# A change to a kernel

A Trainium2 kernel in Tile. Each change is traced through the code before it is run; then its result is given, and at the end why.

## The inputs

From the reference program:

~~~python
D_MODEL = 1024
BATCH = 1
SEQ = 256
DEPTH = 2
N_MEM = 256
MLSTM_HEADS = 4
MLSTM_HEAD_DIM = D_MODEL // 16
MLSTM_WIDTH = MLSTM_HEADS * MLSTM_HEAD_DIM
MLSTM_CHUNK = 64
MLSTM_CONV = 4
CONF_CHANNELS = D_MODEL // 4
CONF_KERNEL = 31
FOX_HEADS = 8
FOX_HEAD_DIM = D_MODEL // 16
FOX_WIDTH = FOX_HEADS * FOX_HEAD_DIM
FOX_BLOCK = 128
MIX_WIDTH = MLSTM_WIDTH + CONF_CHANNELS + FOX_WIDTH
XATTN_HEADS = 4
XATTN_HEAD_DIM = D_MODEL // 8
XATTN_WIDTH = XATTN_HEADS * XATTN_HEAD_DIM
D_FF = ((8 * D_MODEL // 3) + 255) // 256 * 256
N_EXPERTS = 8
TOP_K = 2
EXPERT_FF = D_FF
N_DENSE_LAYERS = (DEPTH + 1) // 2
N_MOE_LAYERS = DEPTH // 2
EPS = 1e-6
IN_SPLITS = (2 * MLSTM_WIDTH, MLSTM_WIDTH, MLSTM_WIDTH, MLSTM_HEADS, MLSTM_HEADS,
             2 * CONF_CHANNELS, FOX_WIDTH, FOX_WIDTH, FOX_WIDTH, FOX_HEADS)
IN_WIDTH = sum(IN_SPLITS)
IN_SPLIT_IDX = tuple(int(i) for i in np.cumsum(IN_SPLITS)[:-1])
kernel_name = "hybrid_mlstm_conformer_fox_moe_block"
~~~

The reference program's inputs, by name, type and shape:

~~~text
x: float32 [1, 256, 1024]
mem: float32 [1, 256, 1024]
norm_mix_w: float32 [2, 1024]
w_in: float32 [2, 1024, 3088]
mlstm_conv_w: float32 [2, 4, 512]
mlstm_conv_b: float32 [2, 512]
mlstm_b_i: float32 [2, 4]
mlstm_b_f: float32 [2, 4]
mlstm_norm_w: float32 [2, 256]
conf_conv_w: float32 [2, 31, 256]
conf_conv_b: float32 [2, 256]
conf_ln_w: float32 [2, 256]
conf_ln_b: float32 [2, 256]
fox_b_f: float32 [2, 8]
w_out: float32 [2, 1024, 1024]
norm_xattn_w: float32 [2, 1024]
norm_mem_w: float32 [2, 1024]
xattn_w_q: float32 [2, 1024, 512]
xattn_w_kv: float32 [2, 1024, 1024]
xattn_w_o: float32 [2, 512, 1024]
norm_ffn_w: float32 [2, 1024]
ffn_w_gate: float32 [1, 1024, 2816]
ffn_w_up: float32 [1, 1024, 2816]
ffn_w_down: float32 [1, 2816, 1024]
router_w: float32 [1, 1024, 8]
moe_w_gate: float32 [1, 8, 1024, 2816]
moe_w_up: float32 [1, 8, 1024, 2816]
moe_w_down: float32 [1, 8, 2816, 1024]
norm_final_w: float32 [1024]
~~~

## The kernel

This version passes the check below. Parts that the changes do not touch are left out, as marked.

~~~python
from contextlib import ExitStack, nullcontext
from itertools import chain, cycle, islice, repeat
import concourse.bass as bass
import concourse.tile as tile
from concourse import mybir
F32 = mybir.dt.float32
F32R = mybir.dt.float32r
BF16 = mybir.dt.bfloat16
I32 = mybir.dt.int32
AF = mybir.ActivationFunctionType
ALU = mybir.AluOpType
AX = mybir.AxisListType
PSUM = bass.MemoryType.PSUM
P = 128
T = 256
NT = T // P
D = 1024
KD = D // P
DEPTH = 2
FF = 2816
NFC = FF // 256
E = 8
EPS = 1e-6
NEG = -1e30
MAGIC = 1597463007.0
NSP = 132
NORMS = {"mix": 90, "xattn": 98, "mem": 106, "ffn": 114}
WOUT = (2, 3, 1, 0)
SEQ = ("ffmffcmf", "mcmmmcm")
TAPS = (4, 2)
# ... lines 31 to 37 stand in the diff
NSHORT = 4
PLACES = (None, 0, 4, 1, 5, 2, 6, 3)
GROUPS = ((0,), (1, 2), (3, 4), (5, 6), (7,))
KEEP = 20
def run(gen):
    for _ in gen:
        pass
def order(pattern, **gens):
    for c in pattern:
        yield from islice(gens[c], 1)
class Norm:
    pass
class Halves:
    def __init__(self, *tiles):
        self.tiles = tiles
    def __getitem__(self, at):
        p, s = at
        h = s.start // 1024
        return self.tiles[h][p, s.start - h * 1024:s.stop - h * 1024]
class Trunk:
# ... lines 58 to 64 stand in the diff
        self.cut = CUT[0]
        self.build()
    def weight_order(self):
        a, o = self.a, []
        rows = lambda w, j: w[j * 256:(j + 1) * 256, :].rearrange("(k p) n -> p k n", p=P)
        xk = lambda l, j: (("xk", l, j), a["xk"][l, j])
        for l in range(DEPTH):
# ... lines 72 to 80 left out
            o += [(("out", l, j), rows(a["w_out"][l], j)) for j in WOUT]
# ... lines 82 to 85 left out
            o += [(("xo", l, j), rows(a["xattn_w_o"][l], j)) for j in range(2)]
            if l == 0:
                o += [xk(l + 1, 0)]
            if l % 2 == 0:
                m = l // 2
                gu = [(("gu", l, fc, k), a["ffn_gu"][m, fc, k]) for fc in range(NFC) for k in range(2)]
                dn = [(("dn", l, fc), rows(a["ffn_w_down"][m], fc)) for fc in range(NFC)]
            else:
                m = l // 2
# ... lines 95 to 101 stand in the diff
                o += dn[:1] + gu[:2]
                dn, gu = dn[1:], gu[2:]
            if l % 2 == 0:
                o += [xk(l + 1, 1)]
        return o
    def expert_gu(self, m, q, fc, hf):
        gu = self.a["moe_gu"]
        if q == 0:
            return gu[m, E - 1, fc, hf]
        return lambda: gu[m, bass.ds(self.ids[PLACES[q]], 1), fc, hf].rearrange("o p n -> p (o n)")
    def expert_dn(self, m, q, fc):
        dn = self.a["moe_w_down"]
        if q == 0:
            return dn[m, E - 1, fc * 256:(fc + 1) * 256, :].rearrange("(k p) n -> p k n", p=P)
        return lambda: dn[m, bass.ds(self.ids[PLACES[q]], 1), fc * 256:(fc + 1) * 256, :].rearrange(
            "o (k p) n -> p (o k) n", p=P)
    def load(self, src):
        src = src() if callable(src) else src
        slot = self.free.pop(0)
        st = slot()
# ... lines 122 to 131 stand in the diff
            for c in range(0, 1024, self.cut):
                s = slice(q * 1024 + c, q * 1024 + c + self.cut)
                with tc.issue_after(self.hold.ins) if self.hold else nullcontext():
                    nc.vector.tensor_tensor(wl[:, s], st[:, s], wh[:, s].bitcast(F32), op=ALU.subtract)
        self.free.append(slot)
        return wh, wl
    def spare(self):
        tile = self.big("wsp", F32, (P, 2048))
        self.free.append(lambda: tile)
        return self.free[-1]
    def stage(self):
        while self.free and self.nload < len(self.order):
            if self.free[0] is self.kept and self.nload >= len(self.order) - KEEP:
                self.free.pop(0)
                continue
            self.loaded.append(self.load(self.order[self.nload][1]))
            self.nload += 1
    def ahead(self, splits):
        while self.nsplit < min(splits, len(self.order)):
            self.stage()
            self.ready[self.order[self.nsplit][0]] = self.halve(*self.loaded.pop(0))
            self.nsplit += 1
        self.stage()
    def w(self, *key):
        assert self.order[self.nused][0] == key, (self.order[self.nused][0], key)
# ... lines 157 to 162 stand in the diff
        const = self.const = pool("const", 1)
        self.wst = pool("wst", STAGES[0])
# ... lines 165 to 171 stand in the diff
        self.nr = pool("nr", 2)
        self.prm = const.tile([P, DEPTH, NSP], F32, name="prm")
        nc.sync.dma_start(self.prm, a["prm"].rearrange("l p n -> p l n"))
        x = self.x = const.tile([P, NT, D], F32, name="x")
        for i in range(NT):
            nc.sync.dma_start(x[:, i, :], a["x"][0, i * P:(i + 1) * P, :])
        self.onesb = const.tile([P, P], BF16, name="onesb")
        nc.gpsimd.memset(self.onesb, 1.0)
        self.warm(WARM[0])
        with tc.tile_pool(name="mid", bufs=1) as self.md, tc.tile_pool(name="wkb", bufs=2) as self.wb:
            with tc.tile_pool(name="tmp", bufs=1) as tmp:
# ... lines 183 to 186 left out
                self.ident = const.tile([P, P], F32, name="ident")
                nc.vector.tensor_scalar(self.ident, jf, 0.0, None, op0=ALU.is_equal)
                self.identb = self.md.tile([P, P], BF16, name="identb")
                nc.vector.tensor_copy(self.identb, self.ident)
# ... lines 191 to 196 left out
                self.ones = const.tile([P, P], F32, name="ones")
                nc.vector.memset(self.ones, 1.0)
# ... lines 199 to 207 left out
                nc.vector.scalar_tensor_tensor(s2, sf, 0.0, s1, op0=ALU.is_equal, op1=ALU.add)
# ... lines 209 to 212 left out
                self.slots = const.tile([P, P], BF16, name="slots")
                nc.vector.tensor_copy(self.slots, sl)
# ... lines 215 to 218 left out
                self.before = const.tile([P, E, E], F32, name="before")
# ... lines 220 to 222 left out
            with tc.manual_schedule(engines={mybir.EngineType.Activation, mybir.EngineType.DVE}):
# ... lines 224 to 226 left out
                for i, b in blocks:
                    self.turn(self.norm, x[:, i, :], i, b)
                self.warm(WARM[1])
                self.ahead(1)
                for q in blocks[2:]:
                    square(*q)
                self.diagonals(self.norm)
                self.ahead(2)
            for l in range(DEPTH):
                self.mixer(l)
                self.xattn(l)
# ... lines 238 to 246 stand in the diff
            self.moe(0, 1)
    def warm(self, n):
        if n:
            ps = self.psum(name="wm")
            for _ in range(n):
                self.nc.tensor.matmul(ps[:, 0:P], self.onesb, self.onesb, start=True, stop=True)
    def paced(self):
        return self.tc.issue_after(self.mark.ins) if self.mark is not None else nullcontext()
    def urgent(self):
        return self.tc.high_priority(URGENT)
    def weave(self, main, fill, gap):
        main, fill = iter(main), iter(fill)
        while True:
            with self.urgent():
                if next(main, None) is None:
                    return
            t = 0.0
            while t < gap:
                c = next(fill, None)
                if c is None:
                    break
                t += c
    def psum(self, shape=(P, 512), name="ps"):
        return self.ps.tile(list(shape), F32, name=name, tag="ps")
    def big(self, name, dt=F32R, shape=(P, KD, T)):
        return self.t8.tile(list(shape), dt, name=name, tag="t8")
    def m4(self, name, shape):
        return self.md.tile(list(shape), F32, name=name, tag="m4", bufs=5)
    def m2(self, name, shape, dt=F32):
        return self.md.tile(list(shape), dt, name=name, tag="m2", bufs=6)
    def b2(self, name, shape, dt=F32):
        return self.wb.tile(list(shape), dt, name=name, tag="b2", bufs=6)
    def b1(self, name, shape, dt=F32):
        return self.wb.tile(list(shape), dt, name=name, tag="b1", bufs=6)
    def pick(self, h):
        return self.sel[:, h:h + 1].to_broadcast([P, P])
    def mm3(self, out, lh, ll, rh, rl, start, stop):
        nc = self.nc
        nc.tensor.matmul(out, ll, rh, start=start, stop=False)
        nc.tensor.matmul(out, lh, rl, start=False, stop=False)
        nc.tensor.matmul(out, lh, rh, start=False, stop=stop)
    def split(self, hi, lo, src, scale=None):
        self.split_hi(hi, src, scale)
        self.split_lo(hi, lo, src, scale)
    def split_hi(self, hi, src, scale=1.0):
        return self.nc.scalar.activation(hi, src, AF.Copy, scale=1.0 if scale is None else scale)
    def split_lo(self, hi, lo, src, scale=None):
        if scale is None:
            self.nc.vector.tensor_tensor(lo, src, hi.bitcast(F32), op=ALU.subtract)
        else:
            self.nc.vector.scalar_tensor_tensor(lo, src, scale, hi.bitcast(F32), op0=ALU.mult, op1=ALU.subtract)
# ... lines 298 to 305 left out
        for _ in range(3):
# ... lines 307 to 312 left out
        self.nc.scalar.activation(junk, src, AF.Square, scale=1.0 / 32, accum_out=ss)
# ... lines 314 to 323 left out
    def turn(self, n, src, i, b):
        nc = self.nc
        ps = self.psum((P, 4, P), "hnt")
        for k in range(4):
            nc.tensor.transpose(ps[:, k, :], src[:, b * 512 + k * P:b * 512 + (k + 1) * P], self.ident)
        parts = [(slice(None), b * 4 + k, slice(i * P, (i + 1) * P)) for k in range(4)]
        for k, o in enumerate(parts):
            self.turned = self.split_hi(n.h[0][o], ps[:, k, :], n.w[:, o[1]:o[1] + 1])
        for k, o in enumerate(parts):
            self.split_lo(n.h[0][o], n.h[1][o], ps[:, k, :], n.w[:, o[1]:o[1] + 1])
# ... lines 334 to 339 left out
    def diagonals(self, n):
        n.dg = [self.nr.tile([P, P], F32, name="ndg") for _ in range(NT)]
        for i, dg in enumerate(n.dg):
            self.nc.vector.tensor_scalar(dg, self.ident, self.columns(n)[:, i:i + 1], None, op0=ALU.mult)
        return n.dg
    def rows(self, n):
        if n.row is None:
            ps = self.psum(name="nrow")
            n.row = n.keep.tile([P, T], F32, name="nrow")
            for i, dg in enumerate(n.dg or self.diagonals(n)):
                self.nc.tensor.matmul(ps[:, i * P:(i + 1) * P], self.ones, dg, start=True, stop=True)
            self.nc.scalar.activation(n.row, ps[:, 0:T], AF.Copy)
        return n.row
    def both(self, n):
# ... lines 354 to 382 left out
    def scaled(self, n, dst, j, sc=None):
        def post(ps):
            o = dst[:, 2 * j:2 * j + 2, :]
            if sc is None:
                self.mark = self.nc.vector.tensor_tensor(o, ps, self.both(n), op=ALU.mult)
            else:
                self.mark = self.nc.vector.scalar_tensor_tensor(o, ps, sc, self.both(n), op0=ALU.mult, op1=ALU.mult)
# ... lines 390 to 394 left out
    def fm(self, key, hT, post):
        wh, wl = self.w(*key)
        ps = self.psum((P, 2, T), "fm")
        for b in range(2):
            for k in range(KD):
                fs = slice((b * KD + k) * P, (b * KD + k + 1) * P)
# ... lines 401 to 405 left out
    def tm(self, keys, hT, post):
        ps = [self.psum(name="tm") for _ in range(NT)]
        for hf in range(2):
            wh, wl = self.w(*keys[hf])
            for i in range(NT):
                ts = slice(i * P, (i + 1) * P)
                for k in range(4):
                    c = hf * 4 + k
                    fs = slice(k * 512, (k + 1) * 512)
# ... lines 415 to 420 left out
        ps = [[self.psum(name="pr") for _ in range(2)] for _ in range(NT)]
        nk = len(keys)
        def part(i, j, w):
            ts = slice(i * P, (i + 1) * P)
            for n in range(2):
                for k in range(2):
                    c = chunks[j] + k
                    fs = slice(k * 1024 + n * 512, k * 1024 + (n + 1) * 512)
                    self.mm3(ps[i][n], cT[0][:, c, ts], cT[1][:, c, ts], w[0][:, fs], w[1][:, fs],
                             j == 0 and k == 0, j == nk - 1 and k == 1)
                    yield 0.65
                if j == nk - 1:
                    self.flush(norm)
                    self.residual(i, n, ps[i][n], norm)
# ... lines 435 to 443 left out
        xs = self.x[:, i, n * 512:(n + 1) * 512]
# ... lines 445 to 464 left out
        nc.scalar.activation(lf, lf, AF.Exp, scale=-1.0)
# ... lines 466 to 479 left out
        for dst, src, n, f in ((self.ahl, ar, 12, 1.0), (self.nhl, mr, 4, -1.0)):
# ... lines 481 to 490 left out
        ps = self.psum(name="gc")
# ... lines 492 to 498 left out
        st = {}
# ... lines 500 to 520 left out
        def turn(h):
            pe, n = st[h]
            pt = self.psum(name="pt")
            for b in range(n // P):
                nc.tensor.transpose(pt[:, b * P:(b + 1) * P], pe[:, b * P:(b + 1) * P], self.ident)
            pT = self.b2("pT", (P, n))
            nc.scalar.activation(pT, pt[:, 0:n], AF.Copy)
            st[h] = pT
# ... lines 529 to 541 left out
        po, made = {}, {}
# ... lines 543 to 604 left out
        dg = [self.b1("dg", (P, P)) for _ in range(NT)]
# ... lines 606 to 684 left out
        prm = self.prm[:, l, :]
# ... lines 686 to 692 left out
        norm = self.norm
# ... lines 694 to 701 left out
            def post(ps):
                ag = self.b2("ag", (P, 2, T))
                nc.vector.tensor_tensor(ag, ps, self.both(norm), op=ALU.mult)
                sg = self.b1("sg", (P, T))
                nc.scalar.activation(sg, ag[:, 1, :], AF.Tanh, scale=0.5)
                nc.vector.scalar_tensor_tensor(u[:, j, 30:], sg, 1.0, ag[:, 0, :], op0=ALU.add, op1=ALU.mult)
            return post
        def conv(j):
            def post(ps):
                for b in range(2):
                    c = 2 * j + b
                    pad = self.b1("pad", (P, 3 + T))
                    nc.gpsimd.memset(pad[:, 0:3], 0.0)
                    nc.vector.tensor_tensor(pad[:, 3:], ps[:, b, :], self.rows(norm), op=ALU.mult)
                    cv = self.b1("cv", (P, T))
                    nc.vector.tensor_scalar(cv, pad[:, 3:], mw[:, c, 3:4], mb[:, c:c + 1], op0=ALU.mult, op1=ALU.add)
                    for t in range(3):
                        nc.vector.scalar_tensor_tensor(cv, pad[:, t:t + T], mw[:, c, t:t + 1], cv,
                                                       op0=ALU.mult, op1=ALU.add)
                    th = self.b1("th", (P, T))
                    nc.scalar.activation(th, cv, AF.Tanh, scale=0.5)
                    nc.vector.scalar_tensor_tensor(qk[:, c, :], th, 1.0, cv, op0=ALU.add, op1=ALU.mult)
# ... lines 724 to 749 left out
        nc.vector.tensor_scalar(hcol, self.columns(norm), 0.5, None, op0=ALU.mult)
# ... lines 751 to 764 left out
        self.norm = self.begin("xattn", l)
# ... lines 766 to 768 left out
        mid = self.xk(l, 0) if l == 0 else iter(())
        run(taps)
        norm = self.conf_norm(cat, hc, lw, lb)
        self.weave(order(SEQ[0], f=attn, m=heads, c=norm), mid, 0.8)
        run(mid)
        self.weave(order(SEQ[1], c=norm, m=heads), islice(wout, 16), 0.8)
        run(wout)
    def xattn(self, l):
# ... lines 777 to 780 left out
        norm = self.norm
# ... lines 782 to 799 left out
        steps = self.attend(4, scores, values, 4)
# ... lines 801 to 808 left out
        self.norm = self.begin("ffn", l)
# ... lines 810 to 814 left out
    def dense(self, j, l):
        nc = self.nc
        self.router = self.router_weights(0)
        norm = self.norm
# ... lines 819 to 822 left out
        self.norm = after = self.begin("mix", l + 1)
        ps = [[self.psum(name="fd") for _ in range(2)] for _ in range(NT)]
        def down(fc, hh, hl):
            wh, wl = self.w("dn", l, fc)
            for i in range(NT):
                ts = slice(i * P, (i + 1) * P)
                for n in range(2):
                    for k in range(2):
                        fs = slice(k * 1024 + n * 512, k * 1024 + (n + 1) * 512)
                        self.mm3(ps[i][n], hh[:, k, ts], hl[:, k, ts], wh[:, fs], wl[:, fs],
                                 fc == 0 and k == 0, fc == NFC - 1 and k == 1)
                    if fc == NFC - 1:
                        self.flush(after)
                        self.residual(i, n, ps[i][n], after)
        todo = []
        for fc in range(NFC):
            hid = [self.b2(f"hid{s}", (P, 2, T), F32R) for s in "hl"]
            for k in range(2):
                def post(gu):
                    g = self.m2("g", (P, 2, T))
                    nc.vector.tensor_tensor(g, gu, self.both(norm), op=ALU.mult)
                    s = self.b1("fs", (P, T))
                    nc.scalar.activation(s, g[:, 0, :], AF.Silu)
                    nc.vector.tensor_tensor(s, s, g[:, 1, :], op=ALU.mult)
                    self.split(hid[0][:, k, :], hid[1][:, k, :], s)
# ... lines 848 to 858 left out
    def route(self, hT, fill):
# ... lines 860 to 870 left out
        g1, g2 = [self.wb.tile([P, 256], F32, name="es")[:, 0:NT * E * E].rearrange("p (i e f) -> p i e f", i=NT, e=E)
                  for _ in range(2)]
# ... lines 873 to 890 left out
        pos = md.tile([P, NT, E], F32, name="pos")
# ... lines 892 to 894 left out
    def sort(self, pos, gates, pp):
# ... lines 896 to 899 left out
        space = lambda n: self.wb.tile([P, 256], F32, name="es")[:, 0:n * F * F]
# ... lines 901 to 936 left out
        self.ids = [nc.values_load(ids[0:1, r:r + 1], engines=[mybir.EngineType.SP], min_val=0, max_val=F - 1)
                    for r in range(F)]
        return *out, cap, mxi
    def moe(self, j, l):
        tc, nc, a, md, wb, sm = self.tc, self.nc, self.a, self.md, self.wb, self.sm
        hm = [md.tile([P, NT, D], F32R, name=f"hm{s}") for s in "hl"]
        norm = self.norm
        twice = md.tile([P, 2, C], BF16, name="twice")
        eye = md.tile([P, C], F32, name="eye")
        xs = md.tile([P, 2 * KD * C], F32R, name="xs")
        def halves(i, n):
            s = slice(n * 512, (n + 1) * 512)
            self.split(hm[0][:, i, s], hm[1][:, i, s], self.x[:, i, s])
        with tc.manual_schedule(engines={mybir.EngineType.DVE}), self.urgent():
            self.flush(norm)
            halves(0, 0)
            halves(0, 1)
            halves(1, 0)
            lg, pos, sel, pp = self.route(norm.h, lambda: halves(1, 1))
        self.split_ahead = 2
        self.cut = CUT[1]
        rms = norm.keep.tile([P, NT], F32, name="ncol")
        def gather(lists, xg):
            oh = lists[0][0]
            lo = C if lists[0][1] else 0
            w = len(lists) * P - lo
            ohs = oh.rearrange("p i n s -> p i (n s)")
# ... lines 964 to 992 stand in the diff
                if q:
                    q.pop(0)()
        def drain():
            while turns or downs or adds:
                behind()
        def later(step):
            downs.append(step)
            if len(downs) == 1:
                downs.insert(0, lambda: None)
        def evacuate(ps, oh, gate):
            y = []
            po = self.psum(name="eo")
            for i in range(NT):
                nc.tensor.transpose(po[:, i * P:(i + 1) * P], oh[:, i, :].bitcast(F32), self.ident)
            oT = wb.tile([P, T], F32R, name="oT", bufs=1)
            nc.vector.tensor_copy(oT, po[:, 0:T])
            for n in range(2):
                yh = wb.tile([P, 512], F32R, name="yh")
                yl = wb.tile([P, 512], F32R, name="yl")
                self.split(yh, yl, ps[n])
                y.append((yh, yl))
            adds.append(lambda: None)
            for i in range(NT):
                adds.append(lambda i=i: scatter(i, oT, y, gate))
        def scatter(i, oT, y, gate):
            ts = slice(i * P, (i + 1) * P)
            for n in range(2):
                pz = self.psum(name="ez")
                nc.tensor.matmul(pz, oT[:, ts], y[n][1], start=True, stop=False)
# ... lines 1022 to 1028 stand in the diff
                for k in range(2):
                    nc.tensor.transpose(pt[:, k, :], s[:, k * P:(k + 1) * P], self.ident)
                hh = wb.tile([P, 2, P], F32R, name="ehh", bufs=3)
                hl = wb.tile([P, 2, P], F32R, name="ehl", bufs=3)
                self.split(hh, hl, pt)
                later(lambda: down(fc, hh, hl))
            def down(fc, hh, hl):
                wh, wl = dn(fc)
                for n in range(2):
                    for k in range(2):
                        fs = slice(k * 1024 + n * 512, k * 1024 + (n + 1) * 512)
                        self.mm3(ps[n], hh[:, k, :], hl[:, k, :], wh[:, fs], wl[:, fs],
                                 fc == 0 and k == 0, fc == NFC - 1 and k == 1)
                if fc == NFC - 1:
                    evacuate(ps, oh, gate)
            for fc in range(NFC):
                pg = self.psum(name="eg")
                for hf in range(2):
                    wh, wl = gu(fc, hf)
                    for k in range(4):
# ... lines 1049 to 1122 stand in the diff
        nc.vector.tensor_tensor(nm, nm, rms, op=ALU.mult)
        for i in range(NT):
            nc.scalar.activation(gates[:, i, :], lg[:, i, :], AF.Exp, bias=nm[:, i:i + 1], scale=rms[:, i:i + 1])
        nc.vector.tensor_tensor(gates, gates, sel, op=ALU.mult)
        su = md.tile([P, NT], F32, name="esum")
        nc.vector.tensor_reduce(su, gates, axis=AX.X, op=ALU.add)
        nc.vector.reciprocal(su, su)
        nc.vector.tensor_tensor(gates, gates, su[:, :, None].to_broadcast([P, NT, E]), op=ALU.mult)
# ... lines 1131 to 1157 stand in the diff
        fetch = lambda src: self.halve(*self.load(src))
        gus, dns = a["moe_gu"], a["moe_w_down"]
        with tc.If(longest > P):
            with tc.For_i(0, E, 1) as ev:
                pick = sm.tile([P, E], F32, name="pick", bufs=1)
                nc.vector.tensor_scalar(pick, self.slots[:, 0:E], cnt[:, 0:1], None, op0=ALU.is_equal)
                nc.vector.tensor_scalar(cnt, cnt, 1.0, None, op0=ALU.add)
                col = sm.tile([P, 2, NT], F32, name="col", bufs=1)
                tmp = sm.tile([P, NT, E], F32, name="ptmp", bufs=1)
                for s, src in enumerate((pos, gates)):
                    nc.vector.tensor_tensor(tmp, src, pick[:, None, :].to_broadcast([P, NT, E]), op=ALU.mult)
                    nc.vector.tensor_reduce(col[:, s, :], tmp, axis=AX.X, op=ALU.add)
                off = sm.tile([P, 1], F32, name="off", bufs=1)
                nc.vector.tensor_tensor(pick, pick, cap, op=ALU.mult)
                nc.vector.tensor_reduce(off, pick, axis=AX.X, op=ALU.add)
                nc.vector.tensor_scalar(col[:, 0, :], col[:, 0, :], off, None, op0=ALU.subtract)
# ... lines 1174 to 1181 stand in the diff
                       xg, xr, oh[:, :, 0, :], lambda i: col[:, 1, i:i + 1])
                drain()
            self.final()
    def final_weights(self):
# ... lines 1186 to 1199 stand in the diff
            ss = self.nr.tile([P, 2], F32, name="fss")
            for b in range(2):
                self.square(self.x[:, i, b * 512:(b + 1) * 512], ss[:, b:b + 1])
            v = self.nr.tile([P, 1], F32, name="fsv")
            nc.vector.tensor_scalar(v, ss[:, 0:1], ss[:, 1:2], EPS, op0=ALU.add, op1=ALU.add)
            r = self.rsqrt(v, 1)
            for b in range(2):
                s = slice(b * 512, (b + 1) * 512)
                nc.vector.scalar_tensor_tensor(self.o[:, i, s], self.x[:, i, s], r, self.wf[:, s],
                                               op0=ALU.mult, op1=ALU.mult)
                nc.sync.dma_start(self.out[0, i * P:(i + 1) * P, s], self.o[:, i, s])
def trunk(tc, a, out):
    with ExitStack() as ctx:
        Trunk(ctx, tc, a, out)
def pack(inputs):
    import numpy as np
    g = {k: np.asarray(v) for k, v in inputs.items()}
    w = g["w_in"]
    cols = np.split(w, [512, 768, 1024, 1028, 1032, 1544, 2056, 2568, 3080], axis=2)
    m_qk, m_v, m_o, m_i, m_f, c_glu, f_q, f_k, f_v, f_f = cols
    def fm(m):
        L, _, n = m.shape
        return np.ascontiguousarray(m.reshape(L, KD, P, n // 256, 2, P).transpose(0, 3, 2, 4, 1, 5)).reshape(
            L, n // 256, P, 2 * KD * P)
    def tm(m):
        L = m.shape[0]
# ... lines 1226 to 1229 left out
    def chan(m):
        L = m.shape[0]
# ... lines 1232 to 1238 left out
    gates = np.zeros((DEPTH, KD, P, 64), w.dtype)
# ... lines 1240 to 1251 left out
    gu = fm(pair(g["ffn_w_gate"], g["ffn_w_up"], P))
# ... lines 1253 to 1271 left out
~~~

## The check

Each version is built for the chip and then run in the instruction-level simulator with its race detector on. The run must end, and the outputs must be finite and agree with the reference within bounds. A version can fail by a data race, a semaphore race, a deadlock, NaN or inf, wrong values, a read of memory that it has not written, or a refusal by the build. The simulator fills memory that was never written with NaN and refuses most reads of bytes that still belong to an earlier tile. Tile gives a tile its slot at its first write; tiles of one tag take their slots in the order in which the code first writes them, while other ready work may be reordered; a deadlock over slots is found when the kernel is built. The race detector takes semaphore waits and drains, with what follows from them, as order. Queue order serves between TensorE's matmuls and transposes, except in the row-tile case below; on another engine it does not order a compute instruction's write after an earlier compute instruction's read, whatever the distance. It also counts as data races, when nothing orders them, two engines on one PSUM bank and 32-partition quadrant, reads included; two matmuls from different row tiles of one tiling mode into one bank and quadrant; and two Pool instructions in which different Q7 cores both read or both write the same 16 partitions, the cores being counted from each operand's start partition. A wait on an engine's compute instruction covers its earlier compute instructions. Most reads of SBUF or PSUM bytes last written under another tensor's name are refused, padding included.

## Change 1, to the kernel above

~~~diff
--- before.py
+++ after.py
@@ -31,7 +31,7 @@
 LEAD = 1
 CUT = (512, 1024)
 STAGES = (4, 1)
-HALVES = (5, 2)
+HALVES = (5, {"wh": 2, "wl": 1})
 WARM = (40, 72)
 URGENT = 500
 C = 64
@@ -58,7 +58,7 @@
     def __init__(self, ctx, tc, a, out):
         self.ctx, self.tc, self.nc, self.a, self.out = ctx, tc, tc.nc, a, out
         self.order = self.weight_order()
-        self.loaded, self.ready = [], {}
+        self.loaded, self.ready, self.parts, self.due = [], {}, {}, {}
         self.nload = self.nsplit = self.nused = 0
         self.mark = self.hold = self.kept = None
         self.split_ahead = 1
@@ -95,7 +95,7 @@
                 gu = [(("gu", l, q * NFC + fc, k), self.expert_gu(m, q, fc, k))
                       for q in range(E) for fc in range(NFC) for k in range(2)]
                 dn = [(("dn", l, q * NFC + fc), self.expert_dn(m, q, fc)) for q in range(E) for fc in range(NFC)]
-            lead = 3 if l % 2 == 0 else 6
+            lead = 3 if l % 2 == 0 else 4
             o += gu[:lead]
             gu = gu[lead:]
             while gu or dn:
@@ -122,10 +122,11 @@
         dst = st.rearrange("p (a b) -> p a b", b=src.shape[2]) if len(src.shape) == 3 else st
         self.fetched = self.nc.sync.dma_start(dst, src)
         return slot, st
+    def halves(self, name):
+        return Halves(*[next(self.pools[name]).tile([P, 1024], F32R, name=name) for _ in range(2)])
     def halve(self, slot, st):
         nc, tc = self.nc, self.tc
-        pools = [next(self.pools) for _ in range(2)]
-        wh, wl = [Halves(*[p.tile([P, 1024], F32R, name=n) for p in pools]) for n in ("wh", "wl")]
+        wh, wl = self.halves("wh"), self.halves("wl")
         for q in range(2):
             s = slice(q * 1024, (q + 1) * 1024)
             self.halved = nc.scalar.activation(wh[:, s], st[:, s], AF.Copy)
@@ -157,6 +158,55 @@
         self.nused += 1
         self.ahead(self.nused + self.split_ahead)
         return self.ready.pop(key)
+    def post(self, n, where, step):
+        self.due.setdefault((self.nused + n, where), []).append(step)
+    def places(self, *where):
+        for w in where:
+            for step in self.due.pop((self.nused, w), ()):
+                step()
+    def high(self, i, q):
+        if i >= len(self.order) or i < self.nsplit:
+            return
+        if q == 0:
+            self.stage()
+            self.parts[i] = *self.loaded.pop(0), self.halves("wh"), self.halves("wl")
+        _, st, wh, _ = self.parts[i]
+        s = slice(q * 1024, (q + 1) * 1024)
+        self.nc.scalar.activation(wh[:, s], st[:, s], AF.Copy)
+    def low(self, i, q):
+        if i not in self.parts:
+            return
+        slot, st, wh, wl = self.parts[i]
+        s = slice(q * 1024, (q + 1) * 1024)
+        with self.tc.issue_after(self.hold.ins) if self.hold else nullcontext():
+            self.nc.vector.tensor_tensor(wl[:, s], st[:, s], wh[:, s].bitcast(F32), op=ALU.subtract)
+        if q == 1:
+            self.hold = None
+            self.ready[self.order[i][0]] = wh, wl
+            del self.parts[i]
+            self.free.append(slot)
+            self.stage()
+    def slot(self, key, *products):
+        t = self.nused
+        assert self.order[t][0] == key, (self.order[t][0], key)
+        if t + 2 > self.nsplit and t + 1 not in self.parts and t + 1 < len(self.order) and self.order[t + 1][0] not in self.ready:
+            self.high(t + 1, 0)
+            self.high(t + 1, 1)
+        self.places("act")
+        self.high(t + 2, 0)
+        self.low(t + 1, 0)
+        self.places("dve mid", "act mid")
+        self.high(t + 2, 1)
+        self.low(t + 1, 1)
+        w = self.ready.pop(key)
+        products[0](*w)
+        self.places("pe mid")
+        products[1](*w)
+        self.places("pe")
+        self.nused += 1
+    def rest(self):
+        self.places("act", "dve mid", "act mid", "pe mid", "pe")
+        self.nused += 1
     def build(self):
         tc, nc, ctx, a = self.tc, self.nc, self.ctx, self.a
         pool = lambda name, bufs, **k: ctx.enter_context(tc.tile_pool(name=name, bufs=bufs, **k))
@@ -165,7 +215,7 @@
         slot = lambda p: lambda: p.tile([P, 2048], F32, name="wst")
         self.free = [slot(self.wst)] * STAGES[0]
         self.wp = pool("wp", HALVES[0])
-        self.pools = repeat(self.wp)
+        self.pools = {n: repeat(self.wp) for n in ("wh", "wl")}
         self.ps = pool("ps", 8, space=PSUM)
         self.sm = pool("sm", 4)
         self.t8 = pool("t8", 6)
@@ -238,9 +288,11 @@
                 if l % 2 == 0:
                     self.dense(l // 2, l)
         with tc.tile_pool(name="emid", bufs=1) as self.md, tc.tile_pool(name="ewkb", bufs=2) as self.wb, \
-                tc.tile_pool(name="wst2", bufs=STAGES[1]) as wst2, tc.tile_pool(name="wp2", bufs=HALVES[1]) as wp2:
+                tc.tile_pool(name="wst2", bufs=STAGES[1]) as wst2, ExitStack() as more:
             self.free += [slot(wst2)] * STAGES[1]
-            self.pools = cycle([self.wp] * HALVES[0] + [wp2] * HALVES[1])
+            for n, k in HALVES[1].items():
+                p = more.enter_context(tc.tile_pool(name=f"{n}2", bufs=k))
+                self.pools[n] = cycle([self.wp] * HALVES[0] + [p] * k)
             self.xg = [self.big("xg", shape=(P, 2 * KD * P)) for _ in range(2)]
             self.spare()
             self.kept = self.spare()
@@ -964,29 +1016,44 @@
             xg = [t.rearrange("p (k s t) -> p k s t", s=2, t=C) if short else t.rearrange("p (s k t) -> p k s t", s=2, t=P)
                   for t, (_, short) in zip(xg, lists)]
             xr = wb.tile([P, len(lists)], F32, name=f"xr{len(lists)}")
+            at = [slice(m * P + (C if short else 0), (m + 1) * P) for m, (_, short) in enumerate(lists)]
+            ps = {}
+            def products(k):
+                ps[k] = self.psum(name="xg")
+                for s in range(2):
+                    for i in range(NT):
+                        nc.tensor.matmul(ps[k][:, lo:lo + w], hm[1 - s][:, i, k * P:(k + 1) * P], ohs[:, i, lo:lo + w],
+                                         start=s == 0 and i == 0, stop=s == 1 and i == NT - 1)
+            def highs(k):
+                for t, c in zip(xg, at):
+                    self.split_hi(t[:, k, 0], ps[k][:, c], norm.w[:, k:k + 1])
+            def lows(k):
+                for t, c in zip(xg, at):
+                    self.split_lo(t[:, k, 0], t[:, k, 1], ps[k][:, c], norm.w[:, k:k + 1])
+            def scales():
+                ps["r"] = self.psum(name="xr")
+                for m in range(len(lists)):
+                    for i in range(NT):
+                        nc.tensor.matmul(ps["r"][:, m:m + 1], oh[:, i, m, :].bitcast(F32), rms[:, i:i + 1],
+                                         start=i == 0, stop=i == NT - 1)
+            def keep_scales():
+                nc.vector.tensor_copy(xr, ps["r"][:, 0:len(lists)])
             def steps():
                 for k in range(KD):
-                    ks = slice(k * P, (k + 1) * P)
-                    ps = self.psum(name="xg")
-                    for s in range(2):
-                        for i in range(NT):
-                            nc.tensor.matmul(ps[:, lo:lo + w], hm[1 - s][:, i, ks], ohs[:, i, lo:lo + w],
-                                             start=s == 0 and i == 0, stop=s == 1 and i == NT - 1)
-                    at = [slice(m * P + (C if short else 0), (m + 1) * P) for m, (_, short) in enumerate(lists)]
-                    for t, c in zip(xg, at):
-                        self.split_hi(t[:, k, 0], ps[:, c], norm.w[:, k:k + 1])
-                    for t, c in zip(xg, at):
-                        self.split_lo(t[:, k, 0], t[:, k, 1], ps[:, c], norm.w[:, k:k + 1])
-                    if k % 2:
-                        yield 1.0
-                ps = self.psum(name="xr")
-                for m in range(len(lists)):
-                    for i in range(NT):
-                        nc.tensor.matmul(ps[:, m:m + 1], oh[:, i, m, :].bitcast(F32), rms[:, i:i + 1],
-                                         start=i == 0, stop=i == NT - 1)
-                nc.vector.tensor_copy(xr, ps[:, 0:len(lists)])
-                yield 1.0
-            return xg, xr, steps()
+                    products(k)
+                    highs(k)
+                    lows(k)
+                    yield
+                scales()
+                keep_scales()
+            def spread(n):
+                for k in range(KD):
+                    self.post(n + k, "pe", lambda k=k: products(k))
+                    self.post(n + k + 1, "act mid", lambda k=k: highs(k))
+                    self.post(n + k + 2, "dve mid", lambda k=k: lows(k))
+                self.post(n + KD, "pe", scales)
+                self.post(n + KD + 1, "dve mid", keep_scales)
+            return xg, xr, steps, spread
         turns, downs, adds = [], [], []
         def behind():
             for q in (turns, downs, adds):
@@ -1022,7 +1089,7 @@
                 nc.tensor.matmul(pz, oT[:, ts], y[n][0], start=False, stop=True)
                 xs = self.x[:, i, n * 512:(n + 1) * 512]
                 nc.vector.scalar_tensor_tensor(xs, pz, gate(i), xs, op0=ALU.mult, op1=ALU.add)
-        def expert(gu, dn, x, xr, oh, gate, at=lambda fc: None, pre=()):
+        def expert(gu, dn, x, xr, oh, gate):
             ps = [self.psum(name="ed") for _ in range(2)]
             def turn(fc, s):
                 pt = self.psum((P, 2, P), "et")
@@ -1049,74 +1116,135 @@
                         c = hf * 4 + k
                         fs = slice(k * 512, (k + 1) * 512)
                         self.mm3(pg, x[:, c, 0], x[:, c, 1], wh[:, fs], wl[:, fs], c == 0, c == KD - 1)
-                if fc == 0:
-                    run(pre)
                 s = wb.tile([P, 256], F32, name="es")
                 nc.scalar.activation(s, pg[:, 0:256], AF.Silu, scale=xr)
                 nc.vector.scalar_tensor_tensor(s, pg[:, 256:512], xr, s, op0=ALU.mult, op1=ALU.mult)
                 behind()
                 turns.append(lambda fc=fc, s=s: turn(fc, s))
-                at(fc)
-        def short(gu, dn, x, xr, oh, gate, at):
-            ps = [self.psum(name="ed") for _ in range(2)]
+        pending = []
+        def long(x, xr):
+            def part(pg, hf, k, wh, wl):
+                c = hf * 4 + k
+                fs = slice(k * 512, (k + 1) * 512)
+                self.mm3(pg, x[:, c, 0], x[:, c, 1], wh[:, fs], wl[:, fs], c == 0, c == KD - 1)
+            def chain(pg):
+                s = wb.tile([P, 256], F32, name="es")
+                h = [wb.tile([P, 2, P], F32R, name=f"eh{p}", bufs=3) for p in "hl"]
+                pt = self.psum((P, 2, P), "et")
+                def turn():
+                    for k in range(2):
+                        nc.tensor.transpose(pt[:, k, :], s[:, k * P:(k + 1) * P], self.ident)
+                self.post(1, "act", lambda: nc.scalar.activation(s, pg[:, 0:256], AF.Silu, scale=xr))
+                self.post(1, "dve mid", lambda: nc.vector.scalar_tensor_tensor(
+                    s, pg[:, 256:512], xr, s, op0=ALU.mult, op1=ALU.mult))
+                self.post(1, "pe", turn)
+                self.post(2, "act", lambda: self.split_hi(h[0], pt))
+                self.post(2, "dve mid", lambda: self.split_lo(*h, pt))
+                return h
+            def down(ps, h, n, k, start, stop, wh, wl):
+                fs = slice(k * 1024 + n * 512, k * 1024 + (n + 1) * 512)
+                self.mm3(ps[n], h[0][:, k, :], h[1][:, k, :], wh[:, fs], wl[:, fs], start, stop)
+            return part, chain, down
+        def short(x, xr):
             both = x.rearrange("p k s t -> p k (s t)")
             comb = wb.tile([P, C], F32, name="comb")
             nc.vector.tensor_scalar(comb, eye, xr, None, op0=ALU.mult)
-            def turn(fc, g):
+            def part(pg, hf, k, wh, wl):
+                c = hf * 4 + k
+                fs = slice(k * 512, (k + 1) * 512)
+                for w in (wl, wh):
+                    nc.tensor.matmul(pg, both[:, c], w[:, fs], start=c == 0 and w is wl, stop=c == KD - 1 and w is wh)
+            def chain(pg):
+                g = wb.tile([P, 512], F32, name="eg", bufs=1)
+                s = wb.tile([P, 256], F32, name="es")[:, 0:2 * C].rearrange("p (k t) -> p k t", t=C)
+                h = wb.tile([P, 2, P], F32R, name="ehh", bufs=3)
+                hs = h.rearrange("p k (s t) -> p k s t", t=C)
                 pt = self.psum((P, 4, C), "et")
-                for b in range(4):
-                    nc.tensor.matmul(pt[:, b, :], g[:, b * P:(b + 1) * P], comb, start=True, stop=True)
-                s = wb.tile([P, 256], F32, name="es")[:, 0:2 * C].rearrange("p (k t) -> p k t", t=C)
-                nc.scalar.activation(s, pt[:, 0:2, :], AF.Silu)
-                nc.vector.tensor_tensor(s, s, pt[:, 2:4, :], op=ALU.mult)
-                h = wb.tile([P, 2, P], F32R, name="ehh", bufs=3).rearrange("p k (s t) -> p k s t", t=C)
-                self.split(h[:, :, 0, :], h[:, :, 1, :], s)
-                later(lambda: down(fc, h))
-            def down(fc, h):
-                wh, wl = dn(fc)
-                for n in range(2):
-                    for k in range(2):
-                        fs = slice(k * 1024 + n * 512, k * 1024 + (n + 1) * 512)
-                        for w in (wl, wh):
-                            nc.tensor.matmul(ps[n], h[:, k].rearrange("p s t -> p (s t)"), w[:, fs], start=fc == 0 and k == 0 and w is wl,
-                                             stop=fc == NFC - 1 and k == 1 and w is wh)
-                if fc == NFC - 1:
-                    evacuate(ps, oh, gate)
+                def turn():
+                    for b in range(4):
+                        nc.tensor.matmul(pt[:, b, :], g[:, b * P:(b + 1) * P], comb, start=True, stop=True)
+                self.post(1, "act", lambda: nc.scalar.activation(g, pg, AF.Copy))
+                self.post(1, "pe mid", turn)
+                self.post(2, "act", lambda: nc.scalar.activation(s, pt[:, 0:2, :], AF.Silu))
+                self.post(2, "dve mid", lambda: nc.vector.tensor_tensor(s, s, pt[:, 2:4, :], op=ALU.mult))
+                self.post(2, "act mid", lambda: self.split_hi(hs[:, :, 0, :], s))
+                self.post(3, "dve mid", lambda: self.split_lo(hs[:, :, 0, :], hs[:, :, 1, :], s))
+                return h
+            def down(ps, h, n, k, start, stop, wh, wl):
+                fs = slice(k * 1024 + n * 512, k * 1024 + (n + 1) * 512)
+                for w in (wl, wh):
+                    nc.tensor.matmul(ps[n], h[:, k], w[:, fs], start=start and w is wl, stop=stop and w is wh)
+            return part, chain, down
+        def leave(ps, oh, gate):
+            y = [[wb.tile([P, 512], F32R, name=f"y{p}") for p in "hl"] for _ in range(2)]
+            po = self.psum(name="eo")
+            oT = wb.tile([P, T], F32R, name="oT", bufs=1)
+            def rows():
+                for i in range(NT):
+                    nc.tensor.transpose(po[:, i * P:(i + 1) * P], oh[:, i, :].bitcast(F32), self.ident)
+            def scatter(pz, i, n):
+                for v in y[n][::-1]:
+                    nc.tensor.matmul(pz, oT[:, i * P:(i + 1) * P], v, start=v is y[n][1], stop=v is y[n][0])
+            def add(pz, i, n):
+                xs = self.x[:, i, n * 512:(n + 1) * 512]
+                nc.vector.scalar_tensor_tensor(xs, pz, gate(i), xs, op0=ALU.mult, op1=ALU.add)
+            rows()
+            for n in range(2):
+                self.post(1 + n, "act", lambda n=n: self.split_hi(y[n][0], ps[n]))
+                self.post(1 + n, "dve mid", lambda n=n: self.split_lo(*y[n], ps[n]))
+            self.post(1, "dve mid", lambda: nc.vector.tensor_copy(oT, po[:, 0:T]))
+            for n in range(2):
+                for i in range(NT):
+                    pz = self.psum(name="ez")
+                    self.post(2 + 2 * n + i, "pe", lambda pz=pz, i=i, n=n: scatter(pz, i, n))
+                    self.post(3 + 2 * n + i, "dve mid", lambda pz=pz, i=i, n=n: add(pz, i, n))
+        def expert_slots(q, kind, x, xr, oh, gate, at):
+            ps = [self.psum(name="ed") for _ in range(2)]
+            part, chain, down = kind(x, xr)
             for fc in range(NFC):
                 pg = self.psum(name="eg")
                 for hf in range(2):
-                    wh, wl = gu(fc, hf)
-                    for k in range(4):
-                        c = hf * 4 + k
-                        fs = slice(k * 512, (k + 1) * 512)
-                        for w in (wl, wh):
-                            nc.tensor.matmul(pg, both[:, c], w[:, fs], start=c == 0 and w is wl,
-                                             stop=c == KD - 1 and w is wh)
-                g = wb.tile([P, 512], F32, name="eg", bufs=1)
-                nc.scalar.activation(g, pg, AF.Copy)
-                behind()
-                turns.append(lambda fc=fc, g=g: turn(fc, g))
+                    self.slot(("gu", l, q * NFC + fc, hf), *[
+                        lambda wh, wl, k=k: [part(pg, hf, j, wh, wl) for j in (k, k + 1)] for k in (0, 2)])
+                h = chain(pg)
+                def downs(fc=fc, h=h):
+                    steps = [lambda wh, wl, n=n: [
+                        down(ps, h, n, k, fc == 0 and k == 0, fc == NFC - 1 and k == 1, wh, wl) for k in range(2)]
+                        for n in range(2)]
+                    self.slot(("dn", l, q * NFC + fc), *steps)
+                    if fc == NFC - 1:
+                        leave(ps, oh, gate)
                 at(fc)
+                if pending:
+                    pending.pop(0)()
+                pending.append(downs)
         groups = {}
-        lists = (pos, None)
-        def prepare(n):
+        def lists_of(n):
             places = GROUPS[n]
             oh = wb.tile([P, NT, len(places), P], F32R, name="oh")
             which = [(oh, q % 2 == 1) for q in places]
-            for i in range(NT):
-                for m, q in enumerate(places):
-                    p = pos[:, i, E - 1:E] if q == 0 else by[0][:, i, PLACES[q]:PLACES[q] + 1]
-                    src = twice.rearrange("p s t -> p (s t)") if which[m][1] else self.slots
-                    at = nc.vector.tensor_scalar(oh[:, i, m, :], src, p, None, op0=ALU.is_equal)
-            if n == 0:
-                self.hold = at
-            xg, xr, steps = gather(which, [self.xg[q // 2 % 2] if q % 2 == 0 else xs for q in places])
+            def mark(i, m, q):
+                p = pos[:, i, E - 1:E] if q == 0 else by[0][:, i, PLACES[q]:PLACES[q] + 1]
+                src = twice.rearrange("p s t -> p (s t)") if which[m][1] else self.slots
+                return nc.vector.tensor_scalar(oh[:, i, m, :], src, p, None, op0=ALU.is_equal)
+            marks = [lambda i=i, m=m, q=q: mark(i, m, q) for i in range(NT) for m, q in enumerate(places)]
+            xg, xr, steps, spread = gather(which, [self.xg[q // 2 % 2] if q % 2 == 0 else xs for q in places])
             groups[n] = oh, xg, xr
-            return steps
+            return marks, steps, spread
+        def prepare():
+            marks, steps, _ = lists_of(0)
+            for m in marks:
+                self.hold = m()
+            return steps()
+        def spread(n):
+            marks, _, rest = lists_of(n)
+            for i, m in enumerate(marks):
+                self.post(1 + i, "dve mid", m)
+            rest(1 + len(marks))
         with self.urgent():
-            first = prepare(0)
+            first = prepare()
             self.columns(norm, rms)
-            run(islice(first, KD // 2))
+            run(first)
         nm = md.tile([P, NT], F32, name="emax")
         nc.vector.tensor_reduce(nm, lg, axis=AX.X, op=ALU.max, negate=True)
         gates = md.tile([P, NT, E], F32, name="gates")
@@ -1131,27 +1259,22 @@
         *by, cap, mxi = self.sort(pos, gates, pp)
         nc.vector.tensor_copy(twice, self.slots[:, None, 0:C].to_broadcast([P, 2, C]))
         nc.vector.tensor_tensor(eye, self.ident[:, 0:C], self.ident[:, C:P], op=ALU.add)
-        for n, places in enumerate(GROUPS):
-            oh, xg, xr = groups.pop(n)
-            for m, q in enumerate(places):
-                steps = iter(())
-                def at(fc):
-                    nonlocal steps
-                    self.hold = None
-                    if q == E - 1 and fc == NFC - 3:
-                        self.final_weights()
-                    if m == len(places) - 1 and fc == 3 and n + 1 < len(GROUPS):
-                        steps = prepare(n + 1)
-                    next(steps, None)
-                gu = lambda fc, hf, q=q: self.w("gu", l, q * NFC + fc, hf)
-                dn = lambda fc, q=q: self.w("dn", l, q * NFC + fc)
-                gate = lambda i, q=q: gates[:, i, E - 1:E] if q == 0 else by[1][:, i, PLACES[q]:PLACES[q] + 1]
-                if q % 2:
-                    short(gu, dn, xg[m], xr[:, m:m + 1], oh[:, :, m, :], gate, at)
-                else:
-                    expert(gu, dn, xg[m], xr[:, m:m + 1], oh[:, :, m, :], gate, at, first if q == 0 else ())
         longest = nc.values_load(mxi[0:1, 0:1], min_val=0, max_val=T + P - C)
-        drain()
+        with tc.manual_schedule(engines={mybir.EngineType.PE, mybir.EngineType.Activation, mybir.EngineType.DVE}):
+            for n, places in enumerate(GROUPS):
+                oh, xg, xr = groups.pop(n)
+                for m, q in enumerate(places):
+                    def at(fc):
+                        if q == E - 1 and fc == NFC - 6:
+                            self.final_weights()
+                        if m == len(places) - 1 and fc == 2 and n + 1 < len(GROUPS):
+                            spread(n + 1)
+                    gate = lambda i, q=q: gates[:, i, E - 1:E] if q == 0 else by[1][:, i, PLACES[q]:PLACES[q] + 1]
+                    expert_slots(q, short if q % 2 else long, xg[m], xr[:, m:m + 1], oh[:, :, m, :], gate, at)
+            for step in pending:
+                step()
+            while self.due:
+                self.rest()
         self.final()
         cnt = md.tile([P, 1], F32, name="no")
         nc.vector.memset(cnt, 1.0)
@@ -1174,8 +1297,8 @@
                 oh = wb.tile([P, NT, 1, P], F32R, name="oh1", tag="oh")
                 for i in range(NT):
                     nc.vector.tensor_scalar(oh[:, i, 0, :], self.slots, col[:, 0, i:i + 1], None, op0=ALU.is_equal)
-                (xg,), xr, steps = gather([(oh, False)], [self.xg[1]])
-                run(steps)
+                (xg,), xr, steps, _ = gather([(oh, False)], [self.xg[1]])
+                run(steps())
                 expert(lambda fc, hf: fetch(gus[j, bass.ds(ev, 1), fc, hf].rearrange("o p n -> p (o n)")),
                        lambda fc: fetch(dns[j, bass.ds(ev, 1), fc * 256:(fc + 1) * 256, :].rearrange(
                            "o (k p) n -> p (o k) n", p=P)),
@@ -1186,14 +1309,18 @@
         nc = self.nc
         assert self.kept not in self.free
         self.wf = self.kept()[:, 0:D]
+        ps = [self.psum((P, 4, P), "wf") for b in range(2)]
+        dg = {}
+        def diagonal(k):
+            dg[k] = self.nr.tile([P, P], F32, name="ndg")
+            nc.vector.tensor_scalar(dg[k], self.ident, self.prm[:, 0, 124 + k:125 + k], None, op0=ALU.mult)
+        for k in range(8):
+            b = k // 4
+            self.post(k, "dve mid", lambda k=k: diagonal(k))
+            self.post(k, "pe", lambda k=k: nc.tensor.matmul(ps[k // 4][:, k % 4, :], self.ones, dg[k], start=True, stop=True))
         for b in range(2):
-            ps = self.psum((P, 4, P), "wf")
-            for k in range(4):
-                c = 124 + b * 4 + k
-                dg = self.nr.tile([P, P], F32, name="ndg")
-                nc.vector.tensor_scalar(dg, self.ident, self.prm[:, 0, c:c + 1], None, op0=ALU.mult)
-                nc.tensor.matmul(ps[:, k, :], self.ones, dg, start=True, stop=True)
-            nc.scalar.activation(self.wf[:, b * 512:(b + 1) * 512], ps.rearrange("p k t -> p (k t)"), AF.Copy)
+            self.post(4 + 4 * b, "act", lambda b=b: nc.scalar.activation(
+                self.wf[:, b * 512:(b + 1) * 512], ps[b].rearrange("p k t -> p (k t)"), AF.Copy))
     def final(self):
         nc = self.nc
         for i in range(NT):
~~~

### Trace

1. Hunks in diff order.
 - `HALVES`: the extra pool becomes two 4 KiB `wh` slots and one `wl` slot.
 - `__init__`: adds `parts` and `due`.
 - `weight_order`: the MoE lead goes from 6 to 4.
 - `halve`: draws `wh` and `wl` from separate pool iterators.
 - New `post`, `places`, `high`, `low`, `slot`, `rest`: steps keyed by weight index.
 - `build`: `pools` is a dict, with one added pool per name.
 - `gather`: split into products, highs, lows and scales; returns `steps` and `spread`; PSUM tags `xg`, `xr`.
 - `expert`: loses `at` and `pre`; it serves only the overflow loop.
 - `long`, `short`, `leave`, `expert_slots`: tiles `comb`, `es`, `eg`, `ehh`, `ehl`, `yh`, `yl`, `oT`; PSUM `ed`, `eg`, `et`, `eo`, `ez`.
 - `prepare`/`spread`: marks and gathers of later groups become posted steps.
 - Driver loop: manual order on PE, Activation and DVE; then pending steps and `rest`.
 - Overflow loop: calls `steps()`.
 - `final_weights`: posted diagonals and matmuls.

2. Space. The old extra pool held two tags of 2 x 4 KiB, 16 KiB. The new ones hold 8 + 4 = 12 KiB, so weight halves shrink by 4 KiB. Work tiles keep their sizes and buffer counts in the printed lines, so growth is not a concern.

3. Weight halves: can a first write starve? In slot t, `high(t + 2, 0)` writes `wh`, while t and t+1 still hold theirs: six half tiles against 5 + 2 = 7. `wl` of t+2 is first written only in slot t+1, so t and t+1 hold four against six. The products of t-1 precede slot t in PE's trace order. No starvation.

4. Startup. The printed `self.ahead(self.nused + self.split_ahead)` leaves `nsplit` at least `nused + 1`. If `nsplit = t + 1`, the guard in `slot` converts t+1 at once, then t+2, and `low(t + 1)` makes it ready. If `nsplit = t + 2`, both are ready and only t+2 enters `parts`. Neither case pops a missing key.

5. Weight order against use. With a lead of 4, the order is gu0 (2), gu1 (2), dn0, gu2 (2), dn1, and so on, with fc numbered 0 to 87 across experts. The driver runs two gu slots per fc, then pops one pending dn, which first exists at fc 1. These agree. At the end, 172 remaining gu make 86 rounds (dn0 to dn85); then come dn86 and dn87. Total 176 + 88 = 264, so relative slot 262 is dn86 and 263 is dn87. The asserted keys match.

6. Does the long chain finish before its dn? For expert 0, fc 0 uses slots 0 and 1; `chain` posts with `nused = 2`, so Silu and transposes fall in slot 3, and `split_hi`/`split_lo` in slot 4. Slots 2 and 3 are gu1 and slot 4 is dn0. In `slot`, `places("act")` and `places("dve mid", ...)` precede `products[0]`, so `h` is written before it is read. For fc 1, posted at `nused = 4`, the splits fall in slot 6 and dn1 is slot 7. Good.

7. Does the short chain finish, which takes three slots? A middle fc with gu in slots s and s+1 posts at `nused = s + 2`: g copy and `turn` in s+3, Silu, multiply and `split_hi` in s+4, `split_lo` at "dve mid" of s+5. Slot s+2 is the previous dn, s+3 and s+4 the next gu, and s+5 this dn. The low half is written just before the products of s+5, with no slot to spare.

8. PSUM: can eight `ps` tiles all be live? Around an expert boundary, with the old last dn in S2, `leave` writes `eo`; old `ed` tiles end at S4 and S5; the new `ed` pair starts in S5. At S3 the live ones are two old `ed`, `eo`, one or two `eg` and one `et`. During a spread, `xg` k is written at 5+k and last read at 7+k, adding about two to `ed`, `eg` and `et`. Both stay under eight.

9. `final_weights` at the last expert's fc 5: 166 gu + 81 dn = 247 slots used. `KEEP` stops new loads into the kept tile from index 244, and 243 is released in slot 242, so `assert self.kept not in self.free` holds. Diagonals run in slots 247 to 254; the copies at 251 and 255 follow their matmuls. Fine.

10. Spread timing: a two-place group has four marks, so products start at offset 5 and `keep_scales` runs at 14. After fc 2, eight more fc give 24 slots. `xr` and both `xg` tiles are written before the next group begins.

11. The last trip of the last expert, q = 7, a short one. Fc 87 has its gu in relative slots 260 and 261, so `h = chain(pg)` posts with `nused = 262`. The g copy and `turn` fall in 263, `split_hi` in 264, `split_lo` in 265. Then `pending.pop(0)()` runs dn86 in slot 262, whose `h` was finished by its posts at 260 to 262. `pending.append(downs)` holds dn87.

12. Does anything advance slots before dn87? The lines are `for step in pending: step()` and only afterwards `while self.due: self.rest()`. So dn87 runs as slot 263. Inside it, `places("act")` copies g from pg, and `products[0](*w)` then calls `nc.tensor.matmul(ps[n], h[:, k], ...)`. At that point `turn` of fc 87 has not been issued; it comes at "pe mid", after `products[0]`. `split_hi(hs[:, :, 0, :], s)` and `split_lo` come later still, inside `rest` at 264 and 265. The two gu slots that separate chain and dn in step 7 do not exist at the tail.

13. What is read there? `h` is a fresh `ehh` tile: `wb.tile([P, 2, P], F32R, name="ehh", bufs=3)`. No printed line writes it under that name before the matmuls of slot 263. The tracer sees the reads first, so the later splits become writes after those reads and no wait can bring the data forward. The bytes are either unallocated or from an older `ehh` tile. Manual order keeps the PE sequence as traced, so this is not a matter of scheduling luck.

14. Remaining places: after dn87 `leave` posts at 265 and on, and `rest` drains all of `due`, so `final` follows the additions. `hold` is cleared at the first finished `low`. The lambdas bind `k`, `n`, `i` and `fc` by default arguments, and `at` is called at once. Nothing else stands out.

15. Weighing: the one fault is certain on every schedule. The final down projection of the last expert reads its hidden tile before any write. Neither a race nor a slot cycle was found ahead of it. The likely report is a read of memory that this tile has not written or that still belongs to an earlier tile. A refusal by the builder, for a tile read without a slot, is the next possibility, then NaN. The forecast is a failure by an unwritten read.

Verdict before the run: it reads memory that it has not written, or goes out of bounds (chance of passing: 4 in 100).

### Result

The version read memory that it had not written, or went out of bounds.

~~~text
RuntimeError: Attempt to read data for sbuf tensor ehh_13770 (id: 2426) accessed memory that's potentially conflicting with
  - ehh_13574 (line 1160, 
~~~

## Trying a fix

Steps 12 and 13 found it: `ehh_13770` is fc 87's unwritten `h`, read in slot 263. Line 1160, beside `ehh_13574`, is `short`'s `ehh` allocation; the message is cut there. The repair must run the posts of 263 to 265 before dn87, without moving its weight index.

~~~diff
--- before.py
+++ after.py
@@ -1273,4 +1273,8 @@
                     expert_slots(q, short if q % 2 else long, xg[m], xr[:, m:m + 1], oh[:, :, m, :], gate, at)
             for step in pending:
+                used = self.nused
+                while self.due:
+                    self.rest()
+                self.nused = used
                 step()
             while self.due:
~~~

The added loop issues the copy, `turn`, Silu, product and both splits before dn87. Restoring `nused` to 263 keeps the key assertion true, and slot 262 has already made dn87's weights ready. `leave` then posts from 265 onward and the existing loop drains it. No tile or buffer is added. The remaining risk is a separate fault in the manual order or the overflow branch that the early stop hid. Chance of passing: 77 in 100.

The patched version passed the check.

The run confirms that running the chain's posts before dn87 removes the unwritten read, and that the slots and PSUM pass as patched. The overflow branch was built with it, but nothing printed shows that the run entered that branch. The patched version was not run on a chip. It cures the fault. In the tail, no weight slot's products lie between the chain's steps and dn87. The last trip of `expert_slots` could hold the same loop.

## Why change 1 failed

The deciding rule is the check's refusal to read bytes that still belong to an earlier tile. The order of write and read comes from the code. Before the change, `drain()` emptied `turns`, `downs` and `adds` together through `behind()`, and a down projection entered `downs` only from its own `turn`, after `self.split`. The last hidden tile was therefore always written first.

A chip would be harmed: the matmuls would use old bytes as the hidden values of the last expert's last chunk, fc 87 (not run).

The trace in hindsight. The forecast of the trace was right, and steps 11 to 13 decided it. One detail of step 1 is false: `xg` and `xr` are names of PSUM tiles, not tags, since `psum` gives every tile the tag `ps`; nothing rested on it. Step 8 gave only an approximate PSUM count ("about two"). The failing version was built and stopped at a refused read, and the patched version passed, which closes the doubt about a slot deadlock there and in step 3. The result also settles step 15's alternatives, a builder refusal or NaN, in favour of the unwritten read. No second fault showed once the tail was mended.

To carry over. When a software pipeline posts work to later slots, check the tail: after the last producer, count whether enough slots still run before its consumer, as the weight order guarantees only in the middle.
